# A change to a kernel

A Trainium2 kernel in raw Bass. Each change is traced through the code before it is run; then its result is given, and at the end why.

## The inputs

From the reference program:

~~~python
D_MODEL = 1024
BATCH = 1
SEQ = 512
DEPTH = 1
CHUNK = 64
MIX_WIDTH = D_MODEL
CONV_W = MIX_WIDTH // 2
LRU_W = MIX_WIDTH - CONV_W
N_CONV_HEADS = 8
N_LRU_HEADS = 8
CONV_HD = CONV_W // N_CONV_HEADS
LRU_HD = LRU_W // N_LRU_HEADS
SHORT_CONV_K = 3
LRU_CONV_K = 4
LRU_C = 8.0
N_IN = 3 * CONV_W + 2 * LRU_W
PEER_HEADS = 8
PEER_TOPK = 16
N_KEYS = 128
N_EXPERTS = N_KEYS * N_KEYS
PEER_DK = 128
PEER_DK_HALF = PEER_DK // 2
PEER_BLOCK = 128
EPS = 1e-6
Q_BLOCK = 128
A_HEADS = 8
A_HEAD_DIM = 64
A_WIDTH = A_HEADS * A_HEAD_DIM
B_HEADS = 8
B_Q_RANK = 256
B_KV_RANK = 128
B_NOPE = 64
B_ROPE = 32
B_V_DIM = 64
B_WIDTH = B_HEADS * B_V_DIM
ROPE_BASE = 10000.0
FFN_HIDDEN = 2816
NORM_EPS = 1e-6
NEG_INF = -1e30
IN_SIZES = (A_WIDTH, A_WIDTH, A_WIDTH, A_HEADS, B_Q_RANK, B_KV_RANK, B_ROPE, D_MODEL, D_MODEL)
IN_WIDTH = 3 * A_WIDTH + A_HEADS + B_Q_RANK + B_KV_RANK + B_ROPE + 2 * D_MODEL
_drawn_inputs = setup_inputs
def setup_inputs(seed=0):
    out = dict(first_inputs(seed))
    for name, value in second_inputs(seed + 1).items():
        if name != "x":
            out[name + "_2"] = value
    return out
def setup_inputs(seed=0):
    import zlib
    import numpy as np
    out = dict(_drawn_inputs(seed))
    spreads = {}
    factors = {'norm1_g': 4.772,
     'conv_b_b': 2.77,
     'b_r': 8.0,
     'b_i': 8.0,
     'gn_a': 8.0,
     'gn_b': 8.0,
     'norm2_g': 6.252,
     'norm_mix_g_2': 3.368,
     'q_a_norm_g_2': 8.0,
     'kv_a_norm_g_2': 8.0,
     'b_gate_2': 8.0,
     'norm_ffn_g_2': 6.956}
    for name, (base, spread) in spreads.items():
        noise = np.random.default_rng([zlib.crc32(name.encode()), seed]).standard_normal(out[name].shape)
        drawn = base * np.exp(spread * noise) if base else spread * noise
        out[name] = __import__('jax').numpy.asarray(drawn.astype(out[name].dtype))
    for name, factor in factors.items():
        out[name] = (out[name] * factor).astype(out[name].dtype)
    return out
~~~

## The kernel

This version passes the check below. Parts that the changes do not touch are left out, as marked.

~~~python
import math
from contextlib import ExitStack
import numpy as np
import concourse.bass as bass
from concourse import mybir
F32 = mybir.dt.float32
F32R = mybir.dt.float32r
I32 = mybir.dt.int32
U32 = mybir.dt.uint32
ALU = mybir.AluOpType
ACT = mybir.ActivationFunctionType
AX_X = mybir.AxisListType.X
P = 128
T = 512
D = 1024
KD = D // P
TB = T // P
# ... lines 18 to 20 left out
HEADS = 8
HEAD_DIM = 64
LRU_C = 8.0
TOPK = 16
# ... lines 25 to 36 stand in the diff
NOPE = 64
FFN_TILES = 22
# ... lines 39 to 43 left out
SPLIT = 3
# ... lines 45 to 47 left out
ROWS_AT = 256
TOGETHER = 2
HEAD_SUMS = 16
# ... lines 51 to 62 left out
CONST_AT = {}
# ... lines 64 to 68 left out
def two_pi_parts(scale, bits, n):
    rest, parts = 2 * math.pi * scale, []
    for _ in range(n):
        unit = 2.0 ** (math.floor(math.log2(rest)) + 1 - bits)
        part = math.floor(rest / unit) * unit
# ... lines 74 to 79 left out
    def inc(self, key):
        self.count += self.step
        if self.counting:
            assert key not in self.values, key
            self.values[key] = self.count
        assert self.values[key] == self.count, key
        return self.sem, self.step
# ... lines 87 to 89 left out
        return key in self.values
# ... lines 91 to 94 left out
class Banks:
    def __init__(self, tensors):
        self.tensors, self.order, self.at = tensors, [], {}
    def take(self, key):
        self.at[key] = len(self.order) % len(self.tensors)
        self.order.append(key)
        return self.tensors[self.at[key]]
# ... lines 102 to 125 left out
MIX_ORDER = list(range(KEPT, N_GROUPS)) + list(range(KEPT))
PLAN = weight_plan()
BLOCK_AT = {name: n for n, name in enumerate(PLAN)}
# ... lines 129 to 141 left out
def build(nc, a, out_cols, values, counting):
    with ExitStack() as ctx:
        def sb(name, shape, dt=F32, scope=ctx):
            return scope.enter_context(nc.sbuf_tensor(name, shape, dt))
        def sem(name):
            return ctx.enter_context(nc.semaphore(name))
        def signal(name, step=1):
            return Signal(sem(name), step, values.setdefault(name, {}), counting)
# ... lines 150 to 160 left out
        columns_landed = signal("columns_landed", 16)
        consts_landed = signal("consts_landed", 16)
# ... lines 163 to 169 stand in the diff
        weight_landed = [signal(f"weight{i}_landed", 16) for i in range(2)]
        position_landed = signal("position_landed", 16)
# ... lines 172 to 182 left out
        banks = Banks([ctx.enter_context(nc.psum_tensor(f"bank{i}", [P, T], F32)) for i in range(N_BANKS)])
# ... lines 184 to 186 left out
        scope = ExitStack()
        x = sb("residual", [P, KD, T], F32, scope)
        scope.close()
        scope = ExitStack()
# ... lines 191 to 193 left out
        scope = ExitStack()
        latent_kv_hi = sb("latent_kv_hi", [P, T], F32R, scope)
        latent_kv_lo = sb("latent_kv_lo", [P, T], F32R, scope)
# ... lines 197 to 209 stand in the diff
        table = sb("rotation_table", [P, T])
        w_raw = [sb(f"weights_raw{i}", [P, BLOCK]) for i in range(RAW)]
        w_hi = [sb(f"weights_hi{i}", [P, BLOCK], F32R) for i in range(SPLIT)]
        w_lo = [sb(f"weights_lo{i}", [P, BLOCK], F32R) for i in range(SPLIT)]
        scope = ExitStack()
# ... lines 215 to 226 left out
        i_gate = sb("i_gate", [P, 4, T], F32, scope)
        u_fac = sb("u_fac", [P, 4, T], F32, scope)
# ... lines 229 to 234 stand in the diff
        decay, minus_decay = lam_t[:, 3, :], lam_t[:, 4, :]
# ... lines 236 to 238 left out
        y_hi = [h_hi[:, c, :] for c in range(4)] + [lru_hi[:, c, :] for c in range(4)]
# ... lines 240 to 246 stand in the diff
        sums16 = sb("sums", [P, 4, TOPK, TOPK], F32, route)
        best = sb("best", [P, HEADS, TOPK], F32, route)
# ... lines 249 to 251 left out
        chosen = sb("chosen", [P, 3, HEADS * TOPK], F32, route)
# ... lines 253 to 259 left out
        scores = sb("scores", [P, TB, HEADS, 2, N_KEYS], F32, route)
        column_at = half_at[:].rearrange("p c h s -> p c (h s)")
# ... lines 262 to 282 stand in the diff
        att = ExitStack()
        h_scale = sb("h_scale", [P, T], F32, att)
# ... lines 285 to 290 stand in the diff
        final_rstd = sb("final_rstd", [P, T], F32, att)
        stats = sb("att_stats", [P, 64, 3], F32, att)
        k_rot = sb("k_rot", [P, T], F32R, att)
        cosine = sb("cosine", [P, T], F32, att)
        scope = ExitStack()
# ... lines 296 to 298 left out
        scope = ExitStack()
# ... lines 300 to 302 left out
        scope = ExitStack()
# ... lines 304 to 309 left out
        scope = ExitStack()
# ... lines 311 to 346 left out
        scope = ExitStack()
# ... lines 348 to 352 left out
        def const(name):
            lo, hi = CONST_AT[name]
            return consts[:, lo:hi]
        def col(name, i=0):
            c = COLUMN_AT[name] + i
            return columns[:, c:c + 1]
# ... lines 359 to 364 left out
        ADA_ROWS = {0: 0, 1: 1, 3: 2, 4: 3, 8: 4, 9: 5, 11: 6, 12: 7}
# ... lines 366 to 374 left out
        def ada_done(j):
            return pe["ada", j] if j in ADA_ROWS else dve["ada", j]
        PAIR = {}
# ... lines 378 to 383 stand in the diff
        def held_bank(k):
            return banks["held", k] if k < N_BANKS else stat_bank
# ... lines 386 to 405 left out
        for tb in range(1, TB):
            step = 2 if tb == TB - 1 else 1
            ROUTED_AT.append([ROUTED_AT[-1][-1] + 1 + step * n for n in range(ROUTE_STEPS)])
        TURNED_AT = {ROUTED_AT[tb][-1] + 1: tb for tb in range(SCATTERED, TB)}
# ... lines 410 to 420 stand in the diff
        def placed_part(tb, quad, half, part):
            return banks["place", tb, quad, half][:].rearrange("p (t h n) -> p h n t", t=2, h=2)[:, part]
        def tensor():
            M = nc.tensor
            def take(key):
                bank = banks.take(key)
                before = banks.before(key)
                for done in (act, dve):
# ... lines 429 to 454 stand in the diff
                return M.matmul(bank, w_l, m_h, start=False, stop=stop)
            def sums(key, tiles, at, groups=False, blocks=range(TB)):
# ... lines 457 to 470 left out
            h_hi_tiles, h_lo_tiles = tiles_of(h_hi), tiles_of(h_lo)
# ... lines 472 to 482 left out
            def shift_columns(half):
                M.wait_ge(*act["ada_row", half])
                for q in range(4):
                    at = ROWS_AT + 4 * half + q
# ... lines 487 to 489 left out
            rows = sorted(ADA_ROWS)
# ... lines 491 to 493 left out
            row = [take(("ada_row", half)) for half in range(2)]
# ... lines 495 to 505 left out
            ready = h_ready("h1")
# ... lines 507 to 613 left out
            for h in range(HEADS + 1):
                if 2 <= h < HEADS:
                    product(("q", h), BLOCK_AT["w_q", h], h_hi_tiles, h_lo_tiles)
                if h:
# ... lines 618 to 620 left out
                    for c in range(2):
                        bank = take(("score", h - 1, c))
                        for tb in range(TB):
                            ins = M.matmul(bank[:, tb * N_KEYS:(tb + 1) * N_KEYS],
                                           q_tile[64 * c:64 * c + 64, (h - 1) % 2, tb * P:(tb + 1) * P],
# ... lines 626 to 632 stand in the diff
                for n in range(3):
                    ins = M.transpose(bank[:, n * P:(n + 1) * P], chosen[:, n, :], const("ident"))
# ... lines 635 to 645 left out
            for j in range(AHEAD * GROUP):
                if j in TURNED_AT:
# ... lines 648 to 653 stand in the diff
                    for n in range(GROUP):
                        hidden_product((g + 1) * GROUP + n)
                m_hi, m_lo = mixed[PAIR[g]]
# ... lines 657 to 668 stand in the diff
                if s == 0:
                    M.wait_ge(*pool["x2_added", 0, 6])
# ... lines 671 to 685 left out
            def queries(n):
# ... lines 687 to 690 left out
                for key in names:
                    take(key)
                    at = key[1] if n == 0 else key[1] + (2 if key[0] == "q_swap" else 0)
# ... lines 694 to 741 left out
            def gate_part(n, half):
                b = BLOCK_AT["w_gates2", n]
                hi, lo = w_hi[b % SPLIT], w_lo[b % SPLIT]
# ... lines 745 to 794 left out
            def att_values(head_no):
# ... lines 796 to 802 left out
                for kb in range(TB):
                    blocks = slice(4 * kb, 3 * kb + TB)
                    hi, lo = v_hi[kind][:, kb, pair], v_lo[kind][:, kb, pair]
# ... lines 806 to 809 left out
            def branch(name, k, first):
                side = 4 if first else 0
                product((name, k), BLOCK_AT["w_" + name, k // 2], tiles_of(att_hi[:, side:side + 4], 4),
                        tiles_of(att_lo[:, side:side + 4], 4), (lambda tile: att_split(side + tile)) if k == 0 else None,
                        order=range(4), at=k % 2 * 512)
# ... lines 815 to 861 left out
            for m in range(KD - 1):
                bank = take(("down", m))
                for c in range(3):
                    n = BLOCK_AT["w_ffn_down", m, c]
                    width = block_width(n) // P
# ... lines 867 to 904 left out
        def scalar():
# ... lines 906 to 925 left out
            def root(key, at, n, width):
                S.activation(rms[:, at:at + n], stat_bank[:, at:at + n], ACT.Sqrt, bias=col("eps"),
                             scale=1.0 / width).then_inc(*act.inc(key))
# ... lines 929 to 994 left out
            def head_squares(tiles):
# ... lines 996 to 1006 left out
                at = HEAD_SUMS + 8 * tiles[0]
                S.wait_ge(*pe["head_sum", tiles[-1]])
                root(("head_root", tiles[0]), at, 8 * len(tiles), HEAD_DIM)
            def head_expand(tiles):
                for c in tiles:
                    at = HEAD_SUMS + 8 * c
# ... lines 1013 to 1075 left out
            for h in range(HEADS + 1):
                if h < HEADS:
# ... lines 1078 to 1083 left out
                    S.activation(q_tile[:, h % 2, :], banks["q", h][:], ACT.Copy).then_inc(*act.inc(("q", h)))
                if h:
                    for c in range(2):
                        S.wait_ge(*pe["score", h - 1, c])
                        S.activation(scores[:, :, h - 1, c, :], banks["score", h - 1, c][:].rearrange("p (t n) -> p t n", t=TB),
                                     ACT.Copy).then_inc(*act.inc(("score", h - 1, c)))
            def hidden_gelu(j):
# ... lines 1091 to 1095 left out
                if g > KEPT + 1 and n == 0:
                    S.wait_ge(*dve["mix_lo", g - 2, GROUP - 1])
                if g == KEPT + 1 and n in (0, HALF):
# ... lines 1099 to 1105 stand in the diff
                S.activation(w, w, ACT.Exp).then_inc(*act.inc(("softened", tb)))
            def turned(tb):
                S.wait_ge(*pe["turn", tb])
                if tb >= SCATTERED + 2:
                    S.wait_ge(*dve["hot", tb - 2, QUADS - 1])
                S.activation(route_hi[tb % 2][:], banks["turn", tb][:, 2 * P:3 * P], ACT.Copy).then_inc(*act.inc(("route_hi", tb)))
                S.activation(chosen_t[tb % 2][:].rearrange("p n t -> p (n t)"), banks["turn", tb][:, 0:3 * P], ACT.Copy) \
                    .then_inc(*act.inc(("turn", tb)))
            def placed(tb, quad):
                t0 = 4 * quad
                at, s = t0 % TOK, (tb * P + t0) // TOK
                if at == 0 and s >= SCATTERED * (P // TOK) + 2:
                    S.wait_ge(*stage_stored[s % 2][s - 2])
# ... lines 1119 to 1124 left out
            for j in range(AHEAD * GROUP):
                for tb in range(TB):
                    if ROUTED_AT[tb][-2] == j:
                        soften(tb)
                if j in TURNED_AT:
# ... lines 1130 to 1138 stand in the diff
                g = MIX_ORDER[i]
                S.wait_ge(*dve["mixed", g, n])
# ... lines 1141 to 1149 stand in the diff
                        mix_hi(i, n)
                        hidden_gelu((g + 1) * GROUP + n)
                for k in range(KD):
# ... lines 1153 to 1158 stand in the diff
                    if i == len(MIX_ORDER) - 1:
                        S.wait_ge(*dve["x2", g, k])
                        if k == 0:
                            S.wait_ge(*pe["v", MIX_ORDER[i - 1], KD - 1])
                        S.activation(h_hi[:, k, :], x[:, k, :], ACT.Copy, scale=gain_mix[:, k:k + 1]) \
                            .then_inc(*act.inc(("h3_hi", k)))
                        for s in range(2):
                            first = k == 0
                            if k > 1:
                                S.wait_ge(*pool["x2_added", s, k - 1])
                            S.activation(scaled[:, s, :] if first else square[:, s, :], x[:, k, :], ACT.Square,
                                         scale=col("final", k) if s else 1.0).then_inc(*act.inc(("x2_square", s, k)))
# ... lines 1171 to 1177 left out
            S.activation(r_new, r_new, ACT.Sqrt, bias=col("eps"), scale=1.0 / D).then_inc(*act.inc("x2_new"))
            split_hi(BLOCK_AT["w_latent2", 1] + 3)
            S.wait_ge(*pe["h_scale"])
            S.activation(h_scale[:], banks["h_scale"][:], ACT.Copy).then_inc(*act.inc("h_scale"))
# ... lines 1182 to 1248 left out
            def exponent(u):
# ... lines 1250 to 1254 left out
                S.activation(prob[u % 4][:, 0:n], banks["att", u][:, 0:n], ACT.Exp, bias=stats[:, u, 0:1],
                             accum_out=stats[:, u, 1:2]).then_inc(*act.inc(("att", u)))
# ... lines 1257 to 1356 left out
        def vector():
# ... lines 1358 to 1369 left out
            def chain(ins, key=None):
                steps[0] += 1
                ins.then_inc(*dve.inc(key or ("step", steps[0])))
                V.wait_ge(*dve.now())
# ... lines 1374 to 1398 left out
            def low(key, dst, tmp, hi, shift=None):
                if shift is None:
                    V.tensor_tensor(dst, tmp, hi.bitcast(F32), ALU.subtract).then_inc(*dve.inc(key))
                else:
                    V.scalar_tensor_tensor(dst, tmp, shift, hi.bitcast(F32), ALU.add, ALU.subtract).then_inc(*dve.inc(key))
# ... lines 1404 to 1548 left out
            def add_to_x(k, product, key, gate=None, done=None):
                V.wait_ge(*pe[done or product])
                if gate is None:
                    V.tensor_tensor(x[:, k, :], banks[product][:], x[:, k, :], ALU.add).then_inc(*dve.inc(product))
                else:
                    V.scalar_tensor_tensor(x[:, k, :], banks[product][:], gate, x[:, k, :], ALU.mult, ALU.add) \
                        .then_inc(*dve.inc(product))
                dve.also(key, product)
# ... lines 1557 to 1616 left out
            def route_tokens(tb):
# ... lines 1618 to 1651 left out
                if tb < SCATTERED:
                    chain(V.tensor_copy(column_u, chosen[:, 1, :]))
                    chain(V.tensor_scalar(column_at[:, 0, :], column_u, 3, None, ALU.logical_shift_right))
# ... lines 1655 to 1667 stand in the diff
                if quad == 0:
                    V.wait_ge(*act["turn", tb])
# ... lines 1670 to 1672 left out
                elif tb > SCATTERED:
                    V.wait_ge(*pe["place", tb - 1, QUADS - N_HOT + quad])
# ... lines 1675 to 1678 left out
                for t in range(4):
                    for part, w in enumerate((route_hi[tb % 2][:].bitcast(F32), route_lo[tb % 2][:])):
                        steps[0] += 1
                        V.tensor_scalar(weights[:, t, part, :], const("iota"), placed[:, 1, t0 + t:t0 + t + 1],
                                        w[:, t0 + t:t0 + t + 1], ALU.is_equal, ALU.mult) \
                            .then_inc(*dve.inc(("hot", tb, quad) if (t, part) == (3, 1) else ("step", steps[0])))
            def placed_quad(tb, quad):
                for half in range(2):
# ... lines 1687 to 1692 stand in the diff
                next(routers[0])
            ada_columns(40, 48, 0.0, "gate2")
            for j in range(AHEAD * GROUP):
                for tb in range(TB):
                    if j in ROUTED_AT[tb]:
                        next(routers[tb])
                for tb, quad in QUADS_AT.get(j, ()):
# ... lines 1700 to 1714 stand in the diff
                g = MIX_ORDER[i]
                v = hidden[g % 2][:, n, :].rearrange("p (s t) -> p s t", t=TOK)
# ... lines 1717 to 1720 left out
                if g >= KEPT:
                    V.wait_ge(*act["u", g * GROUP + n])
                V.tensor_tensor(v, v, weight[g % 2][:, :, n, :], ALU.mult).then_inc(*dve.inc(("mixed", g, n)))
# ... lines 1724 to 1727 left out
            def table_steps():
# ... lines 1729 to 1732 left out
                for scale, parts in ((256.0, two_pi_parts(256.0, 10, 5)), (1.0, two_pi_parts(1.0, 14, 2))):
                    yield chain(V.tensor_scalar(turns[:], table[:], 1.0 / (2 * math.pi * scale), rounder, ALU.mult, ALU.add))
                    yield chain(V.tensor_scalar(turns[:], turns[:], -rounder, None, ALU.add))
                    for part in parts:
                        yield chain(V.scalar_tensor_tensor(table[:], turns[:], -part, table[:], ALU.mult, ALU.add))
                yield chain(V.tensor_scalar(table[:], table[:], col("phase"), None, ALU.add))
# ... lines 1739 to 1744 stand in the diff
                    for n in range(GROUP):
                        mix_tile(i, n)
                        split_lo(BLOCK_AT["expert_u", (g + 1) * GROUP + n] + 2)
                for k in range(KD):
                    split_lo(BLOCK_AT["expert_v", g * KD + k] + 2)
# ... lines 1750 to 1756 stand in the diff
                            .then_inc(*dve.inc(("x2", g, k)))
# ... lines 1758 to 1763 stand in the diff
                                               ALU.mult, ALU.subtract).then_inc(*dve.inc(("h3_lo", k)))
            V.wait_ge(*act["sine"])
# ... lines 1766 to 1899 left out
                V.tensor_reduce(stats[:, u, 0:1], banks["att", u][:, 0:n], AX_X, ALU.max, negate=True) \
# ... lines 1901 to 2027 left out
        def gpsimd():
            G = nc.gpsimd
# ... lines 2030 to 2039 left out
            def x_adds(name, k, ready):
# ... lines 2041 to 2044 left out
                if 0 < k < KD - 1:
                    G.wait_ge(*ready)
                    G.tensor_tensor(scaled[:, 0, :], scaled[:, 0, :], square[:, k % 2, :], ALU.add) \
                        .then_inc(*pool.inc((name + "_added", k)))
            G.memset(zeros[:], 0.0).then_inc(*pool.inc("zeros"))
            split_lo(1)
            G.memset(padded[:, :, 0:3], 0.0).then_inc(*pool.inc("pad"))
            for i in range(8):
                split_lo(i + 2)
            G.memset(conv_pad[:, :, 0:2], 0.0).then_inc(*pool.inc("conv_pad"))
            for i in range(8, 18):
                split_lo(i + 2)
            def head_lo(c):
                G.wait_ge(*act["y_hi", c])
                G.tensor_tensor(y_lo[c], temporary(c), y_hi[c].bitcast(F32), ALU.subtract).then_inc(*pool.inc(("y_lo", c)))
# ... lines 2060 to 2068 left out
                if k < KD - 1:
                    x_adds("x1", k, act["x1_square", k])
# ... lines 2071 to 2090 stand in the diff
                    if i >= 2:
                        G.wait_ge(*dve["mix_lo", MIX_ORDER[i - 2], GROUP - 1])
                    G.dma_start(weight[g % 2][:].rearrange("p s j t -> p (s j t)"),
                                coefs[g].rearrange("p s j t -> p (s j t)")).then_inc(*weight_landed[g % 2].inc(g))
                    if g < KEPT:
                        G.wait_ge(*hidden_stored[g % 2][g, HALF])
                        G.dma_start(hidden[g % 2][:], hidden_store[g]).then_inc(*hidden_landed[g % 2].inc(g))
# ... lines 2098 to 2105 stand in the diff
                    if k:
                        G.wait_ge(*act["x2_square", s, k])
                        if k > 1:
                            G.wait_ge(*pool["x2_added", s, k - 1])
# ... lines 2110 to 2113 left out
            for u, (kind, h, i) in enumerate(UNITS):
                p = prob[u % 4][:, 0:(i + 1) * P]
                G.wait_ge(*dve["att_sum", u])
                G.tensor_scalar(p, p, stats[:, u, 2:3], None, ALU.mult).then_inc(*pool.inc(("att_prob", u)))
# ... lines 2118 to 2123 left out
            for f in range(FFN_TILES):
                G.wait_ge(*act["silu", f])
                if f == 0:
                    G.wait_ge(*act["ffn_scale"])
                G.tensor_tensor(silu[:, f % 2, :], silu[:, f % 2, :], ffn_scale[:], ALU.mult).then_inc(*pool.inc(("silu", f)))
            for m in range(KD - 1):
                x_adds("x4", m, act["x4_square", m])
        def sync():
# ... lines 2132 to 2189 left out
            Y.wait_ge(*dve["gain2"])
# ... lines 2191 to 2202 left out
            def store_stage(tb, quad):
                s = (tb * P + 4 * quad) // TOK
                Y.wait_ge(*dve["place", tb, quad, 1])
                Y.dma_start(coefs[:, :, s, :, :].rearrange("g p j t -> p g (j t)"),
                            stage[s % 2][:].rearrange("p g j t -> p g (j t)")).then_inc(*stage_stored[s % 2].inc(s))
            for j in range(AHEAD * GROUP):
                for here in QUADS_AT.get(j, ()):
                    if here in QUAD_BEFORE:
# ... lines 2211 to 2220 stand in the diff
                load_weights(BLOCK_AT["expert_v", last * KD + k] + 5)
                Y.wait_ge(*dve["x2", last, k])
# ... lines 2223 to 2233 left out
            def keys_twice(kind):
                for part in range(2):
                    Y.dma_start(key_hi[lo_rows(part), part::2, :].bitcast(F32), key_hi[hi_rows(part), part::2, :].bitcast(F32)) \
                        .then_inc(*k_twice[part].inc(kind))
# ... lines 2238 to 2301 left out
def lay_out(i):
    f32 = np.float32
    half = ROPE // 2
    row = np.arange(P)
    inv = (10000.0 ** (-np.arange(half, dtype=np.float64) / half)).astype(f32)
    is_cos = (row >= 64) & (row < 96)
    first = (row % 32) < half
# ... lines 2309 to 2362 left out
    out["w_out2"] = in_tiles(i["w_out_2"][0])
# ... lines 2364 to 2369 stand in the diff
    import concourse.bacc as bacc
# ... lines 2371 to 2382 left out
~~~

## The check

Each version is built for the chip and then run in the instruction-level simulator with its race detector on. The run must end, and the outputs must be finite and agree with the reference within bounds. A version can fail by a data race, a semaphore race, a deadlock, NaN or inf, wrong values, a read of memory that it has not written, or a refusal by the build. The simulator fills memory that was never written with NaN and refuses most reads of bytes that still belong to an earlier tile.

## Change 1, to the kernel above

~~~diff
--- before.py
+++ after.py
@@ -25,12 +25,15 @@
 N_KEYS = 128
 GROUP = 8
 N_GROUPS = N_KEYS // GROUP
-AHEAD = 14
+AHEAD = 15
 KEPT = AHEAD - 1
 HALF = GROUP // 2
 N_HOT = 2
 TOK = 16
 QUADS = P // 4
+PICKED = 64
+DT = T - PICKED
+ROWS = 4
 SCATTERED = 2
 ROUTE_STEPS = HEADS + HEADS // 2 + 4 + 2
 ROPE = 32
@@ -163,7 +166,8 @@
         gate_w_landed = signal("gate_w_landed", 16)
         keys_landed = signal("keys_landed", 16)
         zeros_stored = [signal(f"zeros{tb}_stored", 16) for tb in range(SCATTERED)]
-        scattered = signal("scattered", 16)
+        scattered = [signal(f"scattered{tb}", 16) for tb in range(SCATTERED)]
+        rows_landed = [signal(f"rows{i}_landed", 16) for i in range(ROWS)]
         stage_stored = [signal(f"stage{i}_stored", 16) for i in range(2)]
         hidden_stored = [signal(f"hidden{i}_stored", 16) for i in range(2)]
         hidden_landed = [signal(f"hidden{i}_landed", 16) for i in range(2)]
@@ -197,13 +201,13 @@
         scope.close()
         v_b_lo = sb("v_b_lo", [P, TB, 512], F32R)
         ada = sb("ada", [P, 48])
-        gain2 = sb("gain2", [P, KD])
         ada_sum = sb("ada_sum", [P, 48])
         h_hi = sb("h_hi", [P, KD, T], F32R)
         h_lo = sb("h_lo", [P, KD, T], F32R)
         square = sb("square", [P, 2, T])
         scaled = sb("scaled", [P, 2, T])
         rms = sb("rms", [P, 96])
+        gain2 = sb("gain2", [P, KD])
         zeros = sb("zeros", [P, P])
         gain_mix = sb("gain_mix", [P, KD])
         gate_bias = sb("gate_bias", [P, 16])
@@ -229,6 +233,7 @@
         conv_pad = sb("conv_pad", [P, 2, T + 2], F32, scope)
         gate_c = sb("gate_c", [P, 2, T], F32, scope)
         a_square = sb("a_square", [P, T], F32, scope)
+        sb("lru_spacer", [P, HEADS], F32, scope)
         lru_hi = sb("lru_hi", [P, 4, T], F32R, scope)
         lru_lo = sb("lru_lo", [P, 4, T], F32R, scope)
         expanded = [a_square, sb("expanded", [P, T], F32, scope)]
@@ -240,7 +245,16 @@
         y_lo = [h_lo[:, c, :] for c in range(4)] + [lru_lo[:, c, :] for c in range(4)]
         scope.close()
         scope = ExitStack()
-        hidden = [sb(f"hidden{i}", [P, GROUP, T], F32, scope) for i in range(2)]
+        hidden = [sb("hidden0", [P, GROUP, DT], F32, scope)]
+        over = ExitStack()
+        last_lo = sb("last_lo", [P, GROUP, DT], F32R, over)
+        over.close()
+        hidden.append(sb("hidden1", [P, GROUP, DT], F32, scope))
+        own_x = sb("own_x", [P, D], F32, scope)
+        row_at = sb("row_at", [P, PICKED], U32, scope)
+        row_share = sb("row_share", [P, PICKED], F32, scope)
+        row_coef = sb("row_coef", [P, PICKED], F32, scope)
+        fold = sb("fold", [P, PICKED], F32, scope)
         route = ExitStack()
         top_s = sb("top_s", [P, HEADS, 2, TOPK], F32, route)
         top_i = sb("top_i", [P, HEADS, 2, TOPK], U32, route)
@@ -262,21 +276,27 @@
         column_f = half_f[:].rearrange("p c h s -> p c (h s)")
         place_f = sums16[:, 0].rearrange("p a b -> p (a b)")[:, 0:HEADS * TOPK]
         column_u = sums16[:, 1].rearrange("p a b -> p (a b)")[:, 0:HEADS * TOPK].bitcast(U32)
-        place_at = sb("place_at", [P, SCATTERED, HEADS * TOPK], U32, route)
-        share = sb("share", [P, SCATTERED, HEADS * TOPK], F32, route)
+        place_at = square[:, 0, 0:SCATTERED * HEADS * TOPK].rearrange("p (b c) -> p b c", b=SCATTERED).bitcast(U32)
+        share = square[:, 1, 0:SCATTERED * HEADS * TOPK].rearrange("p (b c) -> p b c", b=SCATTERED)
         q_tile = scaled
         keys = stage[1][:].rearrange("p g j t -> p (g j t)")[:, 0:HEADS * N_KEYS].rearrange("p (h n) -> p h n", h=HEADS)
         route.close()
-        weight = [sb(f"weight{i}", [P, T // TOK, GROUP, TOK], F32, scope) for i in range(2)]
+        over = ExitStack()
+        last_hi = sb("last_hi", [P, GROUP, DT], F32R, over)
+        over.close()
+        weight = [sb(f"weight{i}", [P, DT // TOK, GROUP, TOK], F32, scope) for i in range(2)]
         mixed_hi = sb("mixed_hi", [P, GROUP, T], F32R, scope)
         mixed_lo = sb("mixed_lo", [P, GROUP, T], F32R, scope)
-        mixed = [(mixed_hi, mixed_lo), (h_hi, h_lo)]
+        mixed = [(mixed_hi, mixed_lo), (h_hi, h_lo), (last_hi, last_lo)]
         position = sb("position", [P, T], I32, scope)
         turns = sb("turns", [P, T], F32, scope)
+        own_sum = sb("own_sum", [P, D], F32, scope)
+        rows = [sb(f"rows{i}", [P, D], F32, scope)[:] for i in range(2)] \
+            + [t[:].rearrange("p k t -> p (k t)") for t in (square, scaled)]
         scope.close()
-        hidden_store = nc.dram_tensor("hidden_store", [KEPT, P, GROUP, T], F32, kind="Internal")
-        coef_store = nc.dram_tensor("expert_coefs", [N_GROUPS * P * T * GROUP, 1], F32, kind="Internal")
-        coefs = coef_store[:].rearrange("(g p s j t) o -> g p s j (t o)", g=N_GROUPS, p=P, s=T // TOK, j=GROUP)
+        hidden_store = nc.dram_tensor("hidden_store", [KEPT, P, GROUP, DT], F32, kind="Internal")
+        coef_store = nc.dram_tensor("expert_coefs", [N_GROUPS * P * DT * GROUP, 1], F32, kind="Internal")
+        coefs = coef_store[:].rearrange("(g p s j t) o -> g p s j (t o)", g=N_GROUPS, p=P, s=DT // TOK, j=GROUP)
         x_store = nc.dram_tensor("x_store", [P, KD, T], F32, kind="Internal")
         rot_store = nc.dram_tensor("rotated_queries", [MASKED, HEADS, T], F32, kind="Internal")
         gate_store = nc.dram_tensor("gate_store", [P, 16, T], F32, kind="Internal")
@@ -285,6 +305,7 @@
         ident_r = sb("ident_r", [P, P], F32R, att)
         causal_r = sb("causal_r", [P, P], F32R, att)
         pick_r = sb("pick_r", [P, HEADS], F32R, att)
+        sb("att_spacer", [P, HEADS], F32, att)
         scope = ExitStack()
         bias_r = sb("key_bias", [P, T], F32R, scope)
         scope.close()
@@ -378,6 +399,10 @@
         for i, g in enumerate(MIX_ORDER):
             second = N_GROUPS - 1 - KEPT
             PAIR[g] = (i - second + 1) % 2 if i >= second else 0
+        PAIR[MIX_ORDER[-1]] = 2
+        ROW_STEPS = {}
+        for q in range(2 * PICKED):
+            ROW_STEPS.setdefault(divmod(GROUP + q * (N_GROUPS - 2) * GROUP // (2 * PICKED), GROUP), []).append(q)
         def beside_u(g):
             return KEPT <= g < N_GROUPS - 1
         HELD = [g for g in MIX_ORDER if not beside_u(g)]
@@ -410,11 +435,13 @@
         QUADS_AT = {}
         for tb in range(SCATTERED, TB):
             first = ROUTED_AT[tb][-1] + 3
+            n_quads = min(QUADS, (DT - tb * P) // 4)
             room = min(QUADS, AHEAD * GROUP - 2 - first)
-            for quad in range(QUADS):
-                QUADS_AT.setdefault(first + quad * room // QUADS, []).append((tb, quad))
+            for quad in range(n_quads):
+                QUADS_AT.setdefault(first + quad * room // n_quads, []).append((tb, quad))
         in_order = [q for j in sorted(QUADS_AT) for q in QUADS_AT[j]]
         QUAD_BEFORE, LAST_QUAD = dict(zip(in_order[1:], in_order)), in_order[-1]
+        LAST_QUAD_AT = max(QUADS_AT) + 1
         def placed_at(tb, quad, half):
             t0 = 4 * quad + 2 * half
             return stage[(tb * P + t0) // TOK % 2][:, :, :, t0 % TOK:t0 % TOK + 2].rearrange("p g j t -> p (g j) t")
@@ -429,26 +456,27 @@
                     if before in done:
                         M.wait_ge(*done[before])
                 return bank
-            def partial(key, bank, n, m_hi, m_lo, tiles, start, stop, ready=None):
+            def partial(key, bank, n, m_hi, m_lo, tiles, start, stop, ready=None, width=T):
                 hi, lo = w_hi[n % SPLIT], w_lo[n % SPLIT]
                 M.wait_ge(*hi_done[n])
                 for i, (c, k) in enumerate(tiles):
                     if ready:
                         for done in ready(k):
                             M.wait_ge(*done)
-                    M.matmul(bank[:], hi[:, c:c + P], m_lo[k], start=start and i == 0, stop=False)
-                    M.matmul(bank[:], hi[:, c:c + P], m_hi[k], start=False, stop=False)
+                    M.matmul(bank[:, 0:width], hi[:, c:c + P], m_lo[k][:, 0:width], start=start and i == 0, stop=False)
+                    M.matmul(bank[:, 0:width], hi[:, c:c + P], m_hi[k][:, 0:width], start=False, stop=False)
                 M.wait_ge(*lo_done(n))
                 for i, (c, k) in enumerate(tiles):
-                    ins = M.matmul(bank[:], lo[:, c:c + P], m_hi[k], start=False, stop=stop and i == len(tiles) - 1)
+                    ins = M.matmul(bank[:, 0:width], lo[:, c:c + P], m_hi[k][:, 0:width], start=False,
+                                   stop=stop and i == len(tiles) - 1)
                 block_over[n] = key
                 return ins
             def tiles_of(m, n=KD):
                 return [m[:, k, :] for k in range(n)]
-            def product(key, n, m_hi, m_lo, ready=None, order=range(KD), at=0):
+            def product(key, n, m_hi, m_lo, ready=None, order=range(KD), at=0, width=T):
                 bank = take(key)
                 tiles = [(at + k * P, k) for k in order]
-                partial(key, bank, n, m_hi, m_lo, tiles, True, True, ready).then_inc(*pe.inc(key))
+                partial(key, bank, n, m_hi, m_lo, tiles, True, True, ready, width).then_inc(*pe.inc(key))
             def three(bank, w_h, w_l, m_h, m_l, start, stop):
                 M.matmul(bank, w_h, m_l, start=start, stop=False)
                 M.matmul(bank, w_h, m_h, start=False, stop=False)
@@ -626,7 +654,15 @@
                                            keys[64 * c:64 * c + 64, h - 1, :], start=True, stop=True)
                         ins.then_inc(*pe.inc(("score", h - 1, c)))
             def hidden_product(j):
-                product(("u", j), BLOCK_AT["expert_u", j], h_hi_tiles, h_lo_tiles)
+                product(("u", j), BLOCK_AT["expert_u", j], h_hi_tiles, h_lo_tiles, width=DT)
+            def own_tokens():
+                for c in range(2):
+                    bank = take(("own_x", c))
+                    for k in range(4):
+                        for part in (h_hi, h_lo):
+                            ins = M.matmul(bank[0:PICKED, k * P:(k + 1) * P], part[:, 4 * c + k, DT:T].bitcast(F32), const("ident"),
+                                           start=part is h_hi, stop=part is h_lo)
+                    ins.then_inc(*pe.inc(("own_x", c)))
             def turn_chosen(tb):
                 bank = take(("turn", tb))
                 M.wait_ge(*dve["routed", tb])
@@ -648,6 +684,8 @@
                     turn_chosen(TURNED_AT[j])
                 for tb, quad in QUADS_AT.get(j, ()):
                     place(tb, quad)
+                if j == 1:
+                    own_tokens()
                 hidden_product(j)
             for i, g in enumerate(MIX_ORDER):
                 if beside_u(g):
@@ -657,12 +695,17 @@
                 for k in range(KD):
                     ready = (lambda n: [act["mix_hi", g, n], dve["mix_lo", g, n]]) if k == 0 else None
                     if beside_u(g):
-                        product(("v", g, k), BLOCK_AT["expert_v", g * KD + k], tiles_of(m_hi), tiles_of(m_lo), ready)
+                        product(("v", g, k), BLOCK_AT["expert_v", g * KD + k], tiles_of(m_hi), tiles_of(m_lo), ready, width=DT)
                     else:
                         if g == HELD[0] and k < N_BANKS:
                             take(("held", k))
-                        partial(("v", g, k), held_bank(k), BLOCK_AT["expert_v", g * KD + k], tiles_of(m_hi), tiles_of(m_lo),
-                                [(n * P, n) for n in range(GROUP)], g == HELD[0], g == HELD[-1], ready).then_inc(*pe.inc(("v", g, k)))
+                        ins = partial(("v", g, k), held_bank(k), BLOCK_AT["expert_v", g * KD + k], tiles_of(m_hi), tiles_of(m_lo),
+                                [(n * P, n) for n in range(GROUP)], g == HELD[0], g == HELD[-1], ready, DT)
+                        if g == HELD[-1]:
+                            M.wait_ge(*dve["fold"])
+                            M.wait_ge(*dve["row", 2 * PICKED - 1])
+                            ins = M.matmul(held_bank(k)[:, DT:T], own_sum[:, k * P:(k + 1) * P], fold[:], start=True, stop=True)
+                        ins.then_inc(*pe.inc(("v", g, k)))
             product("small", BLOCK_AT["w_small2", 0], h_hi_tiles, h_lo_tiles, h_ready("h3"))
             product(("latent", 0), BLOCK_AT["w_latent2", 0], h_hi_tiles, h_lo_tiles)
             for s, n in ((0, 0), (1, 1)):
@@ -1099,7 +1142,16 @@
                     S.wait_ge(*hidden_stored[g % 2][g - 2, n])
                 if j == 0:
                     S.wait_ge(*dve["gate2"])
-                S.activation(hidden[g % 2][:, n, :], banks["u", j][:], ACT.Gelu).then_inc(*act.inc(("u", j)))
+                S.activation(hidden[g % 2][:, n, :], banks["u", j][:, 0:DT], ACT.Gelu).then_inc(*act.inc(("u", j)))
+            def own_tokens():
+                for c in range(2):
+                    S.wait_ge(*pe["own_x", c])
+                    for half in range(2):
+                        S.activation(own_x[half * PICKED:(half + 1) * PICKED, c * T:(c + 1) * T], banks["own_x", c][0:PICKED, :], ACT.Copy) \
+                            .then_inc(*act.inc(("own_x", c) if half else ("own_x_first", c)))
+            def row_gelu():
+                S.wait_ge(*dve["row", PICKED - 1])
+                S.activation(row_coef[:], row_coef[:], ACT.Gelu).then_inc(*act.inc("row_gelu"))
             def soften(tb):
                 w = chosen[:, 2, :].rearrange("p (h s) -> p h s", h=HEADS)
                 S.wait_ge(*dve["shifted", tb])
@@ -1130,9 +1182,11 @@
                     turned(TURNED_AT[j])
                 for tb, quad in QUADS_AT.get(j, ()):
                     placed(tb, quad)
+                if j == 1:
+                    own_tokens()
                 hidden_gelu(j)
-            S.wait_ge(*stage_stored[0][T // TOK - 2])
-            S.wait_ge(*stage_stored[1][T // TOK - 1])
+            S.wait_ge(*stage_stored[0][DT // TOK - 2])
+            S.wait_ge(*stage_stored[1][DT // TOK - 1])
             def mix_hi(i, n):
                 if i >= len(MIX_ORDER):
                     return
@@ -1141,9 +1195,9 @@
                 if n == 0 and i:
                     for pair_over in [MIX_ORDER[b] for b in range(i) if PAIR[MIX_ORDER[b]] == PAIR[g]][-1:]:
                         S.wait_ge(*pe["v", pair_over, KD - 1])
-                    if PAIR[g] and not PAIR[MIX_ORDER[i - 1]] and i > 1:
+                    if PAIR[g] and not PAIR[MIX_ORDER[i - 1]]:
                         S.wait_ge(*pe["u", N_KEYS - 1])
-                S.activation(mixed[PAIR[g]][0][:, n, :], hidden[g % 2][:, n, :], ACT.Copy).then_inc(*act.inc(("mix_hi", g, n)))
+                S.activation(mixed[PAIR[g]][0][:, n, 0:DT], hidden[g % 2][:, n, :], ACT.Copy).then_inc(*act.inc(("mix_hi", g, n)))
             for i, g in enumerate(MIX_ORDER):
                 if beside_u(g):
                     for n in range(GROUP):
@@ -1153,6 +1207,8 @@
                     split_hi(BLOCK_AT["expert_v", g * KD + k] + 3)
                     if not (KEPT <= g < N_GROUPS - 2):
                         mix_hi(i + 1, k)
+                    if PICKED in ROW_STEPS.get((i, k), ()):
+                        row_gelu()
                     if i == len(MIX_ORDER) - 2 and k == KD - 1:
                         S.wait_ge(*dve["angle"])
                         S.activation(table[:], table[:], ACT.Sin).then_inc(*act.inc("sine"))
@@ -1655,13 +1711,21 @@
                     chain(V.tensor_scalar(column_at[:, 1, :], column_u, GROUP - 1, None, ALU.bitwise_and))
                     chain(V.tensor_copy(column_f, column_at))
                     chain(V.scalar_tensor_tensor(place_f, column_f[:, 0, :], float(P), chosen[:, 0, :], ALU.mult, ALU.add))
-                    chain(V.tensor_scalar(place_f, place_f, float(T * GROUP), col("token"), ALU.mult, ALU.add))
+                    chain(V.tensor_scalar(place_f, place_f, float(DT * GROUP), col("token"), ALU.mult, ALU.add))
                     chain(V.scalar_tensor_tensor(place_f, column_f[:, 1, :], float(TOK), place_f, ALU.mult, ALU.add))
                     chain(V.tensor_scalar(place_at[:, tb, :], place_f, float(tb * P * GROUP), None, ALU.add))
                     w_out = share[:, tb, :].rearrange("p (h s) -> p h s", h=HEADS)
                 else:
                     w_out = w
                 chain(V.tensor_tensor(w_out, w, total[:, 1, :].unsqueeze(2).broadcast_to([P, HEADS, TOPK]), ALU.mult), ("routed", tb))
+                if tb == TB - 1:
+                    V.wait_ge(*dve["routed", tb])
+                    for half, to in enumerate((slice(64, 128), slice(0, 64))):
+                        slots = slice(half * PICKED, (half + 1) * PICKED)
+                        V.tensor_copy(row_share[to, :], chosen[64:128, 2, slots]).then_inc(*dve.inc(("row_share", half)))
+                        chain(V.scalar_tensor_tensor(row_coef[to, :], chosen[64:128, 0, slots], float(N_KEYS), chosen[64:128, 1, slots],
+                                                     ALU.mult, ALU.add))
+                        chain(V.tensor_copy(row_at[to, :], row_coef[to, :]), ("row_at", half))
                 yield
             def make_hot(tb, quad):
                 hot, weights, placed, t0 = one_hot[quad % N_HOT], hot_weight[quad % N_HOT], chosen_t[tb % 2], 4 * quad
@@ -1687,6 +1751,7 @@
                     V.wait_ge(*act["placed", tb, quad, half])
                     at = placed_at(tb, quad, half)
                     V.tensor_tensor(at, placed_part(tb, quad, half, 1), at, ALU.add).then_inc(*dve.inc(("place", tb, quad, half)))
+            V.tensor_tensor(fold[:], const("ident")[:, 0:PICKED], const("ident")[:, PICKED:P], ALU.add).then_inc(*dve.inc("fold"))
             routers = [route_tokens(tb) for tb in range(TB)]
             for h in range(HEADS):
                 ada_tile(40 + h)
@@ -1700,15 +1765,16 @@
                     make_hot(tb, quad)
                     if (tb, quad) in QUAD_BEFORE:
                         placed_quad(*QUAD_BEFORE[tb, quad])
+                if j == LAST_QUAD_AT:
+                    placed_quad(*LAST_QUAD)
                 split_lo(BLOCK_AT["expert_u", j] + 2)
-            placed_quad(*LAST_QUAD)
             late = []
             def finish_mix():
                 if late:
                     g, n = late.pop()
                     hi, lo = mixed[PAIR[g]]
                     V.wait_ge(*act["mix_hi", g, n])
-                    low(("mix_lo", g, n), lo[:, n, :], hidden[g % 2][:, n, :], hi[:, n, :])
+                    low(("mix_lo", g, n), lo[:, n, 0:DT], hidden[g % 2][:, n, :], hi[:, n, 0:DT])
             def mix_tile(i, n):
                 if i >= len(MIX_ORDER):
                     return
@@ -1739,6 +1805,24 @@
                 yield chain(V.tensor_scalar(turns[:], table[:], math.pi, -2 * math.pi, ALU.is_gt, ALU.mult))
                 yield chain(V.tensor_tensor(table[:], table[:], turns[:], ALU.add))
                 yield chain(V.tensor_scalar(table[:], table[:], 3.1415925, -3.1415925, ALU.min, ALU.max), "angle")
+            def row_step(q):
+                kind, s = divmod(q, PICKED)
+                row = rows[q % ROWS]
+                if q == 0:
+                    V.wait_ge(*act["own_x", 1])
+                if q == PICKED:
+                    V.wait_ge(*act["row_gelu"])
+                    chain(V.tensor_tensor(row_coef[:], row_coef[:], row_share[:], ALU.mult), "row_coef")
+                V.wait_ge(*rows_landed[q % ROWS][q])
+                if kind == 0:
+                    V.tensor_tensor_reduce(out=row, in0=row, in1=own_x[:], scale=1.0, scalar=0.0, op0=ALU.mult, op1=ALU.add,
+                                           accum_out=row_coef[:, s:s + 1]).then_inc(*dve.inc(("row", q)))
+                elif s == 0:
+                    V.tensor_scalar(own_sum[:], row, row_coef[:, 0:1], None, ALU.mult).then_inc(*dve.inc(("row", q)))
+                else:
+                    V.wait_ge(*dve["row", q - 1])
+                    V.scalar_tensor_tensor(own_sum[:], row, row_coef[:, s:s + 1], own_sum[:], ALU.mult, ALU.add) \
+                        .then_inc(*dve.inc(("row", q)))
             turning = table_steps()
             for i, g in enumerate(MIX_ORDER):
                 if beside_u(g):
@@ -1750,7 +1834,9 @@
                     if not (KEPT <= g < N_GROUPS - 2):
                         mix_tile(i + 1, k)
                     if beside_u(g):
-                        add_to_x(k, ("v", g, k), ("x2", g, k), ada[:, 40 + k:41 + k])
+                        V.wait_ge(*pe["v", g, k])
+                        V.scalar_tensor_tensor(x[:, k, 0:DT], banks["v", g, k][:, 0:DT], ada[:, 40 + k:41 + k], x[:, k, 0:DT],
+                                               ALU.mult, ALU.add).then_inc(*dve.inc(("v", g, k)))
                     elif g == HELD[-1]:
                         V.wait_ge(*pe["v", g, k])
                         V.scalar_tensor_tensor(x[:, k, :], held_bank(k)[:], ada[:, 40 + k:41 + k], x[:, k, :], ALU.mult, ALU.add) \
@@ -1758,6 +1844,8 @@
                         dve.also(("held", k), ("x2", g, k))
                     if i >= len(MIX_ORDER) - KEPT:
                         next(turning, None)
+                    for q in ROW_STEPS.get((i, k), ()):
+                        row_step(q)
                     if i == len(MIX_ORDER) - 1:
                         V.wait_ge(*act["h3_hi", k])
                         V.scalar_tensor_tensor(h_lo[:, k, :], x[:, k, :], gain_mix[:, k:k + 1], h_hi[:, k, :].bitcast(F32),
@@ -2071,20 +2159,23 @@
             for h in range(HEADS):
                 split_lo(BLOCK_AT["w_q", h] + 2)
             split_lo(BLOCK_AT["expert_u", 2])
+            SCATTER_ORDER = [(0, h) for h in range(3)] + [(tb, h + 3 * (1 - tb)) for h in range(5) for tb in range(SCATTERED)] \
+                + [(1, h) for h in range(5, HEADS)]
+            for tb, h in SCATTER_ORDER:
+                if h == 0:
+                    G.wait_ge(*zeros_stored[tb][N_GROUPS - 1])
+                    G.wait_ge(*dve["routed", tb])
+                else:
+                    G.wait_ge(*scattered[tb][h - 1, TOPK - 1])
+                for n in range(TOPK):
+                    c = h * TOPK + n
+                    G.indirect_dma_start(out=coef_store[:], out_offset=bass.IndirectOffsetOnAxis(ap=place_at[:, tb, c:c + 1], axis=0),
+                                         in_=share[:, tb, c:c + 1], in_offset=None, compute_op=ALU.add) \
+                        .then_inc(*scattered[tb].inc((h, n)))
             for tb in range(SCATTERED):
-                G.wait_ge(*zeros_stored[tb][N_GROUPS - 1])
-                G.wait_ge(*dve["routed", tb])
-                for h in range(HEADS):
-                    if h:
-                        G.wait_ge(*scattered[tb, h - 1, TOPK - 1])
-                    for n in range(TOPK):
-                        c = h * TOPK + n
-                        G.indirect_dma_start(out=coef_store[:], out_offset=bass.IndirectOffsetOnAxis(ap=place_at[:, tb, c:c + 1], axis=0),
-                                             in_=share[:, tb, c:c + 1], in_offset=None, compute_op=ALU.add) \
-                            .then_inc(*scattered.inc((tb, h, n)))
-            G.wait_ge(*scattered[SCATTERED - 1, HEADS - 1, TOPK - 1])
-            G.wait_ge(*stage_stored[0][T // TOK - 2])
-            G.wait_ge(*stage_stored[1][T // TOK - 1])
+                G.wait_ge(*scattered[tb][HEADS - 1, TOPK - 1])
+            G.wait_ge(*stage_stored[0][DT // TOK - 2])
+            G.wait_ge(*stage_stored[1][DT // TOK - 1])
             def load_group(i):
                 if i < len(MIX_ORDER):
                     g = MIX_ORDER[i]
@@ -2098,8 +2189,24 @@
             load_group(0)
             load_group(1)
             G.dma_start(position[:], a["positions"]).then_inc(*position_landed.inc("position"))
-            for i in range(2, len(MIX_ORDER)):
-                load_group(i)
+            def load_rows(q):
+                kind, s = divmod(q, PICKED)
+                if q >= ROWS:
+                    G.wait_ge(*dve["row", q - ROWS])
+                G.indirect_dma_start(out=rows[q % ROWS], out_offset=None, in_=a[("rows_u", "rows_v")[kind]],
+                                     in_offset=bass.IndirectOffsetOnAxis(ap=row_at[:, s:s + 1], axis=0)) \
+                    .then_inc(*rows_landed[q % ROWS].inc(q))
+            for half in range(2):
+                G.wait_ge(*dve["row_at", half])
+            load_group(2)
+            for i in range(1, len(MIX_ORDER)):
+                steps_here = [q for k in range(KD) for q in ROW_STEPS.get((i, k), ())]
+                for n, q in enumerate(steps_here):
+                    load_rows(q)
+                    if n == ROWS - 1:
+                        load_group(i + 2)
+                if len(steps_here) < ROWS:
+                    load_group(i + 2)
             last = MIX_ORDER[-1]
             for k in range(KD - 1):
                 for s in range(2):
@@ -2211,10 +2318,11 @@
                         tb, quad = QUAD_BEFORE[here]
                         if 4 * quad % TOK == TOK - 4:
                             store_stage(tb, quad)
+                if j == LAST_QUAD_AT:
+                    store_stage(*LAST_QUAD)
                 load_weights(BLOCK_AT["expert_u", j] + 5)
                 save_hidden(j)
                 store_zeros()
-            store_stage(*LAST_QUAD)
             save_hidden(AHEAD * GROUP)
             last = MIX_ORDER[-1]
             for k in range(KD):
@@ -2364,6 +2472,8 @@
     out["w_ffn_gate"] = in_tiles(i["w_ffn_gate_2"][0])
     out["w_ffn_up"] = in_tiles(i["w_ffn_up_2"][0])
     out["w_ffn_down"] = in_tiles(i["w_ffn_down_2"][0])
+    out["rows_u"] = i["expert_u"][0]
+    out["rows_v"] = i["expert_v"][0]
     out["positions"] = np.broadcast_to(i["positions_2"][0], (P, T))
     return {k: np.ascontiguousarray(v) for k, v in out.items()}
 def kernel(**inputs):
~~~

### Trace

1. Hunks in order.
 - Constants: `AHEAD` 15, so `KEPT` 14; `PICKED` 64, `DT` 448, `ROWS` 4.
 - Semaphores: `scattered` becomes two, and `rows_landed` adds four.
 - Buffers: `gain2` moves; two 32-byte spacers appear; `hidden`, `weight`, `hidden_store` and `coef_store` shrink to DT. `last_lo` lies over `hidden1`, `last_hi` over `weight0`, `place_at`/`share` in `square`, and rows 2 and 3 in `square`/`scaled`. New: `own_x`, `row_at`, `row_share`, `row_coef`, `fold`, `own_sum`.
 - Schedule: `PAIR[last]` = 2, `ROW_STEPS`, `n_quads`, `LAST_QUAD_AT`.
 - PE: `width`, `own_tokens`, the fold matmul.
 - ACT: own copies, `row_gelu`, the `i > 1` test dropped.
 - DVE: row indices, `fold`, `row_step`, x update on 0:DT.
 - Pool: scatter order, `load_rows`, moved `load_group`.
 - Sync: moved last store. Inputs: `rows_u`, `rows_v`.

2. Order numbers. MIX_ORDER = 14, 15, 0..13. `beside_u` holds only for 14, so HELD = 15, 0..13. `second` = 1, so PAIR is 0 at i=0, 1 at i=1, 0 at i=2, up to 0 at i=14, then 2 at i=15. At i=1 `mixed[1]` is h_hi, still read by the u products of group 15. ACT waits `pe["u", N_KEYS - 1]` there because `i > 1` is gone, and `low` on DVE waits `mix_hi`. That closes h_hi and h_lo.

3. Does `last_lo` destroy `hidden1`? Both are [P,8,448], 14336 bytes at one base. The last group is 13, odd, so its hidden data is `hidden1`. `low` writes lo[:, n] from hidden[1][:, n], in place element for element, after `mix_hi` of that n. Tile n touches no other n. Sound.

4. Does `last_hi` destroy live `weight0`? Group 12 (i=14) is its last user. Its multiplies precede those of group 13 on DVE, and ACT waits `dve["mixed", 13, n]` before writing. No later load targets weight[0]. Closed.

5. `place_at`/`share` use 256 fp32 columns in each half of `square`. They are written in late routing steps, after the h2 norm has fed q and the scores. The scatter DMAs read them, and Pool waits both `scattered[tb][HEADS - 1, TOPK - 1]` before any `load_rows`, so rows 2 overwrites them only when finished. `scaled` was `q_tile`; the score matmuls precede routing. The next writer, `x2_square` at i=15, waits DVE's x2, which follows row 127. Any use of `square` inside the unprinted `ada_tile` cannot be checked.

6. Scatter. Order: (0,0..2), then (0,3),(1,0) through (0,7),(1,4), then (1,5..7). Each tb waits its own semaphore at the full count of the prior 16, and none of that tb's next head is in flight then, so the wait is exact. The Trainium skill warns that accumulates on the same bytes lose additions; tb 0 and tb 1 hit different tokens, offset by 1024·tb. Every place is below 16·128·448·8 = 7340032, itself below 2^24, so fp32 holds it exactly.

7. Quads. tb 3 has min(32, 64//4) = 16, the last s = 444//16 = 27 = DT//TOK − 1, and `store_stage(*LAST_QUAD)` at `LAST_QUAD_AT` stores it. `first + 15*room//16` stays at most 117 when room is limited by 118 − first, so `LAST_QUAD_AT` is at most 118 and is reached before 120. `make_hot` refers to tb 2 quads 30 and 31, which exist.

8. Row indices. chosen[64:128] holds tokens 448..511. Half 0 goes to partitions 64..127, half 1 to 0..63. `own_x` holds the 64 tokens in both halves, and `fold` maps p to p % 64, so the two halves add per token. The index chosen0·128 + chosen1 agrees with the scatter's p = chosen0, tile = chosen1 if tiles hold expert p·128 + j; `lay_out` is left out, so this stays unproved. `row_coef` serves as index scratch and is then wholly overwritten by columns s = 0..63 of `accum_out`.

9. Deadlock through Pool? q=0 falls at (1,0), q=64 at (8,0), q=127 at (14,7). `load_group(2)` waits `mix_lo[14,7]`, needing no rows. At i=5 Pool loads four rows, each waiting only on row q−4, already stepped or stepped shortly, then `load_group(7)` waits mix_lo of MIX_ORDER[5], which DVE finishes in its `mix_tile(5, 7)` step at (4,7), before `row_step` of (5,0); its weight was loaded by `load_group(5)` at Pool's i=3. At (8,0) ACT's `row_gelu` waits row 63, stepped at (7,7), and DVE waits the gelu after its own `mix_tile(9,0)`. At i=14 and 15 the calls exceed the list and return. No cycle shows.

10. Row arithmetic. Row q waits its own slot semaphore, and each reload waits `dve["row", q-4]`. `own_sum` is read-modify-written with a wait on q−1. `row_coef` is chained after the gelu product. Each read after write on DVE has a semaphore, as the Trainium skill requires.

11. PSUM. In `own_tokens` four regions of one bank each finish their hi/lo pair before the next start=True. By the Trainium skill a start clears bits, not data, so finished columns survive. The fold matmul starts in columns 448..511 of a held bank after the last held matmul of the other 448 columns; the same rule closes it. PE waits `fold` and row 127, and the increment sits on that last matmul. DVE then reads all 512 columns, all written. g=14 adds only 0:DT to x, and its `("v", g, k)` key still frees the bank.

12. `own_x` banks free through `act["own_x", c]`, the second half's increment; ACT and PE both place it ahead of u 1. Copies to partitions 64..127 start on quadrant boundaries.

13. Region reuse. `rows[0]`, `rows[1]`, `own_sum` lie over routing buffers or later space; Pool has waited stage 26, stage 27, the scatters and `row_at`. The attention buffers follow the last v products on DVE and ACT in printed lines; unprinted DMA loads there cannot be judged. The space total cannot be formed; most growth is met by smaller hidden and weight tiles and the moved `place_at`/`share`.

14. Weighing: nothing printed breaks. The riskiest access is `last_lo` over `hidden1`, closed by `V.wait_ge(*act["mix_hi", g, n])` and its tile-wise in-place form. Remaining doubt rests on the unprinted expert layout and attention loads. The forecast is a pass.

Verdict before the run: it passes the check (chance of passing: 70 in 100).

### Result

The version passed the check. It also gave the right result on a Trainium2 chip.

## Why change 1 passed

A near version failed with a data race:

~~~text
RaceCondition: Single-core race (core 0)
WRITE(h_hi) without proper synchronization with prior op READ(h_hi) which is PE instruction #7324, but this WRITE is only synchronized with PE instructions through #7307.
Prior Instruction I-8688 :  PE Matmult wait:S[weights_lo_by_vector]>=250 out=[dt.float32@bank3_set:[[512, 128], [1, 448]]] in=[dt.float32r@h_hi_set:[[4096, 128], [1, 448]], dt.float32r@weights_lo0_set:[[1024, 128], [1, 128]]] start_tensor_calc=False stop_tensor_calc=False tile_size=(128, 128) tile_position=(0, 0) 
[cut]
~~~

From that version to this one:

~~~diff
--- before.py
+++ after.py
@@ -246,5 +246,9 @@
         scope.close()
         scope = ExitStack()
-        hidden = [sb(f"hidden{i}", [P, GROUP, DT], F32, scope) for i in range(2)]
+        hidden = [sb("hidden0", [P, GROUP, DT], F32, scope)]
+        over = ExitStack()
+        last_lo = sb("last_lo", [P, GROUP, DT], F32R, over)
+        over.close()
+        hidden.append(sb("hidden1", [P, GROUP, DT], F32, scope))
         own_x = sb("own_x", [P, D], F32, scope)
         row_at = sb("row_at", [P, PICKED], U32, scope)
@@ -278,8 +282,11 @@
         keys = stage[1][:].rearrange("p g j t -> p (g j t)")[:, 0:HEADS * N_KEYS].rearrange("p (h n) -> p h n", h=HEADS)
         route.close()
+        over = ExitStack()
+        last_hi = sb("last_hi", [P, GROUP, DT], F32R, over)
+        over.close()
         weight = [sb(f"weight{i}", [P, DT // TOK, GROUP, TOK], F32, scope) for i in range(2)]
         mixed_hi = sb("mixed_hi", [P, GROUP, T], F32R, scope)
         mixed_lo = sb("mixed_lo", [P, GROUP, T], F32R, scope)
-        mixed = [(mixed_hi, mixed_lo), (h_hi, h_lo)]
+        mixed = [(mixed_hi, mixed_lo), (h_hi, h_lo), (last_hi, last_lo)]
         position = sb("position", [P, T], I32, scope)
         turns = sb("turns", [P, T], F32, scope)
@@ -393,4 +400,5 @@
             second = N_GROUPS - 1 - KEPT
             PAIR[g] = (i - second + 1) % 2 if i >= second else 0
+        PAIR[MIX_ORDER[-1]] = 2
         ROW_STEPS = {}
         for q in range(2 * PICKED):
~~~

The easiest place to break is the end of the mix loop. At i = 15 ACT writes `h_hi[:, k, :]` for h3 after waiting `dve["x2", g, k]`, which follows `("v", 13, k)`; the one further wait, at k = 0, is for the last product of group 12. The later products (13, k+1) and on still read all eight mixed tiles of group 13.

With `AHEAD` at 15, `second` is 1, so the old formula gives i = 15 the pair (15 − 1 + 1) % 2 = 1, that is `(h_hi, h_lo)`. `PAIR[MIX_ORDER[-1]] = 2` moves that group to `last_hi`/`last_lo`, so the h3 writes hit tiles no remaining product of group 13 reads. The earlier kernel was protected by parity: `second` was 2 and i = 15 got pair 0.

The near version lacks that line, and its message fits: the write is ordered after PE only through #7307, and a later width-448 matmul, #7324, reads `h_hi`. From #7307 to #7324 is 17 instructions: likely #7307 is the fold matmul of one k, then 16 high-weight matmuls, then the first low-weight matmul of the next k, reading tile 0. The message does not name the write; `h3_hi` at k = 0 is likely.

The code and message decide: a write must be ordered after every earlier read. The overlays hold: `finish_mix` waits `act["mix_hi", g, n]` before `low` overwrites `hidden1` tile by tile, and group 12's multiplies, the last readers of `weight0`, precede group 13's.

The trace in hindsight. Steps 3 and 4 decided the forecast by showing `last_lo` over `hidden1` and `last_hi` over `weight0` safe. Step 2 checked `h_hi` only at i = 1; the trace never compared the h3 writes at i = 15 with the remaining products of group 13, the hazard that pair 2 removes. Steps 5, 8 and 13 rested partly on left-out lines: `ada_tile`, the expert layout and the attention loads. The pass, in the simulator and on the chip, settles the expert row index; for the unseen orderings it shows only that no race was found in this run.

To carry over. When a changed constant flips the parity of alternating buffers, recompute which buffer the last group gets, and check that the next writer of that buffer is ordered after all of that group's reads, not only its current tile's.
